# A change to a kernel

A Trainium2 kernel in raw Bass. Each change is traced through the code before it is run; then its result is given, and at the end why.

## The inputs

From the reference program:

~~~python
D_MODEL = 1024
BATCH = 1
SEQ = 1024
DEPTH = 2
GRID_W = 64
CTX_LEN = 256
N_MIXERS = 3
Q_BLOCK = 128
ROPE_THETA = 10000.0
NORM_EPS = 1e-6
GQA_HEAD_DIM = 128
GQA_HEADS = D_MODEL // GQA_HEAD_DIM
GQA_KV_HEADS = GQA_HEADS // 4
GQA_GROUP = GQA_HEADS // GQA_KV_HEADS
GQA_WIDTH = GQA_HEADS * GQA_HEAD_DIM
GQA_KV_WIDTH = GQA_KV_HEADS * GQA_HEAD_DIM
GQA_PROJ = 2 * GQA_WIDTH + 2 * GQA_KV_WIDTH
NA_HEAD_DIM = 64
NA_HEADS = D_MODEL // NA_HEAD_DIM
NA_WIDTH = NA_HEADS * NA_HEAD_DIM
NA_KH = 8
NA_KW = 16
NA_PROJ = 4 * NA_WIDTH
MLA_HEADS = 8
MLA_Q_LORA = 512
MLA_KV_LORA = 256
MLA_NOPE = 128
MLA_ROPE = 64
MLA_V = 128
MLA_WIDTH = MLA_HEADS * MLA_V
MLA_PROJ = MLA_Q_LORA + MLA_KV_LORA + MLA_ROPE + MLA_WIDTH
kernel_name = 'hybrid_gqa_natten_mla_prefix_dit'
_drawn_inputs = setup_inputs
def setup_inputs(seed: int = 0) -> dict:
    key = jax.random.key(seed)
    ks = jax.random.split(key, 24)
    f32 = jnp.float32
    D = D_MODEL
    n_a = len(range(0, DEPTH, N_MIXERS))
    n_b = len(range(1, DEPTH, N_MIXERS))
    n_c = len(range(2, DEPTH, N_MIXERS))
    def dense(k, shape):
        return jax.random.normal(k, shape, f32) * shape[-2] ** -0.5
    def gain(k, shape):
        return 1.0 + 0.05 * jax.random.normal(k, shape, f32)
    return {
        'x': jax.random.normal(ks[0], (BATCH, SEQ, D), f32),
        'c': jax.random.normal(ks[1], (BATCH, D), f32),
        'ctx': jax.random.normal(ks[2], (BATCH, CTX_LEN, D), f32),
        'c_ctx': jax.random.normal(ks[3], (D,), f32),
        'mod_w': 0.5 * dense(ks[4], (DEPTH, D, 3 * D)),
        'mod_b': 0.01 * jax.random.normal(ks[5], (DEPTH, 3 * D), f32),
        'norm_g': gain(ks[6], (DEPTH, D)),
        'final_g': gain(ks[7], (D,)),
        'ga_w_in': dense(ks[8], (n_a, D, GQA_PROJ)),
        'ga_q_g': gain(ks[9], (n_a, GQA_HEAD_DIM)),
        'ga_k_g': gain(ks[10], (n_a, GQA_HEAD_DIM)),
        'ga_w_out': dense(ks[11], (n_a, GQA_WIDTH, D)),
        'na_w_in': dense(ks[12], (n_b, D, NA_PROJ)),
        'na_rpb': 0.1 * jax.random.normal(ks[13], (n_b, NA_HEADS, 2 * NA_KH - 1, 2 * NA_KW - 1), f32),
        'na_w_out': dense(ks[14], (n_b, NA_WIDTH, D)),
        'mla_w_in': dense(ks[15], (n_c, D, MLA_PROJ)),
        'mla_q_g': gain(ks[16], (n_c, MLA_Q_LORA)),
        'mla_kv_g': gain(ks[17], (n_c, MLA_KV_LORA)),
        'mla_w_uq': dense(ks[18], (n_c, MLA_Q_LORA, MLA_HEADS * (MLA_NOPE + MLA_ROPE))),
        'mla_w_ukv': dense(ks[19], (n_c, MLA_KV_LORA, MLA_HEADS * (MLA_NOPE + MLA_V))),
        'mla_w_out': dense(ks[20], (n_c, MLA_WIDTH, D)),
    }
def setup_inputs(seed=0):
    import zlib
    import numpy as np
    out = dict(_drawn_inputs(seed))
    spreads = {}
    factors = {'ctx': 3.382, 'mod_b': 8.0, 'norm_g': 8.0, 'ga_q_g': 8.0, 'ga_k_g': 8.0, 'na_rpb': 8.0}
    for name, (base, spread) in spreads.items():
        noise = np.random.default_rng([zlib.crc32(name.encode()), seed]).standard_normal(out[name].shape)
        drawn = base * np.exp(spread * noise) if base else spread * noise
        out[name] = __import__('jax').numpy.asarray(drawn.astype(out[name].dtype))
    for name, factor in factors.items():
        out[name] = (out[name] * factor).astype(out[name].dtype)
    return out
~~~

## The kernel

This version passes the check below. Parts that the changes do not touch are left out, as marked.

~~~python
from contextlib import ExitStack, contextmanager
import numpy as np
import concourse.bass as bass
from concourse import mybir
ALU = mybir.AluOpType
ACT = mybir.ActivationFunctionType
F32 = mybir.dt.float32
F32R = mybir.dt.float32r
AX = mybir.AxisListType.X
P = 128
D = 1024
KT = D // P
NCTX, NLAT = 256, 1024
T = NCTX + NLAT
TT = T // P
CT = NCTX // P
GRID_W = 64
EPS = 1e-6
THETA = 10000.0
HD = 128
QH, KVH = 8, 2
GROUP = QH // KVH
NH, ND = 16, 64
# ... lines 24 to 29 left out
STRIP_KEYS = ROWS * KEY_W
KEY_ROWS = 12
LOCAL = KEY_ROWS * KEY_W
NKEYS = LOCAL + NCTX
# ... lines 34 to 41 left out
def rope_tables():
    nf = HD // 4
    inv = (np.float32(THETA) ** (-np.arange(nf, dtype=np.float32) / np.float32(nf))).astype(np.float32)
    t = np.arange(NLAT)
    row, col = (t // GRID_W).astype(np.float32), (t % GRID_W).astype(np.float32)
# ... lines 47 to 64 left out
class Core:
    BASE = 17 * 1024
    def __init__(self, nc, stack):
        self.nc, self.stack, self.top = nc, stack, stack
        self.free = []
        self.sems, self.old_sems = [], []
    def sb(self, name, shape, dt=F32):
        size = int(np.prod(shape[1:])) * 4
        size = (size + 63) // 64 * 64
        for r in self.free:
            if r[0] + size <= r[1]:
                at = r[0]
                r[0] += size
                return self.nc.alloc_sbuf_tensor_at(name, shape, dt, offset=at)
        raise ValueError(f"{name}: {size} bytes in {self.free}")
    def ps(self, name, shape):
        return self.stack.enter_context(self.nc.psum_tensor(name, shape, F32))
    def sem(self, name):
        self.sems.append(self.nc.alloc_semaphore(name=name))
        return self.sems[-1]
# ... lines 85 to 93 left out
        for sem in old:
# ... lines 95 to 103 left out
        self.stack, self.free = keep
    @contextmanager
    def place(self, *ranges):
        keep = self.free
        self.free = [[self.BASE + int(a * 1024), self.BASE + int(b * 1024)] for a, b in ranges]
        yield
# ... lines 110 to 161 stand in the diff
        self.loaded = [c.sem(f"fw_loaded{half}_{tag}") for half in range(2)]
        self.whi, self.wlo = c.sem(f"fw_hi_{tag}"), c.sem(f"fw_lo_{tag}")
    def load(self, sp, half):
        cols = slice(half * P, (half + 1) * P)
        sp.dma_start(self.wbuf[0][:, :, cols], self.w[:, self.col0 + half * P:self.col0 + (half + 1) * P]
                     .rearrange("(k p) n -> p k n", p=P)).then_inc(self.loaded[half], 16)
    def split(self, pool, half):
        raw, hi, lo = (b[:, :, half * P:(half + 1) * P] for b in self.wbuf)
        pool.wait_ge(self.loaded[half], 16)
        pool.tensor_copy(hi, raw).then_inc(self.whi, 1)
        pool.wait_ge(self.whi, half + 1)
        pool.tensor_tensor(lo, raw, hi, ALU.subtract).then_inc(self.wlo, 1)
        pool.wait_ge(self.wlo, half + 1)
class SideVectors:
    def __init__(self, c, io, consts, tag, mod, cols, banks, rows, bufs, halves):
        self.io, self.consts, self.mod, self.cols, self.banks = io, consts, mod, cols, banks
        self.row, self.w, self.halves = rows, bufs, halves
        self.loaded = [c.sem(f"wside_loaded{tag}_{i}") for i in range(len(bufs))]
        self.mm, self.rows, self.turned, self.colsd, self.gains = (c.sem(f"{x}{tag}") for x in (
            "side_mm", "side_rows", "side_turned", "side_cols", "side_gains"))
    def load(self, sp, g):
        half, n = g % 2, len(self.w)
        l, j, b = self.halves[g // 2]
        if g >= n:
            sp.wait_ge(self.mm, g - n + 1)
        at = j * D + b * 512
        sp.dma_start(self.w[g % n][:, :, :], self.io["mod_w"][l, half * 512:(half + 1) * 512, at:at + 512]
                     .rearrange("(k p) n -> p k n", p=P)).then_inc(self.loaded[g % n], 16)
    def product(self, pe, g):
        u, half, n = g // 2, g % 2, len(self.w)
        if half == 0 and u >= len(self.banks):
            pe.wait_ge(self.colsd, u + 1 - len(self.banks))
# ... lines 194 to 198 left out
        last.then_inc(self.mm, 1)
    def take_row(self, eng, u, copy):
        eng.wait_ge(self.mm, 2 * u + 2)
        if u >= len(self.row):
            eng.wait_ge(self.turned, u + 1 - len(self.row))
        copy(self.row[u % len(self.row)][:, :], self.banks[u % len(self.banks)][:, :]).then_inc(self.rows, 1)
    def turn(self, pe, u):
        pe.wait_ge(self.rows, u + 1)
        for m in range(4):
            last = pe.matmul(self.banks[u % len(self.banks)][:, 2 * m:2 * m + 2],
                             self.row[u % len(self.row)][:, m * P:(m + 1) * P],
                             self.consts["lane_sum"][:, :], start=True, stop=True)
        last.then_inc(self.turned, 1)
    def columns(self, dve, u):
        mod, cols = self.mod, self.cols
        l, j, b = self.halves[u]
        at = KT * j + 4 * b
        dve.wait_ge(self.turned, u + 1)
        dve.tensor_tensor(mod[:, l, at:at + 4, :],
                          self.banks[u % len(self.banks)][:, 0:8].rearrange("p (j s) -> p j s", s=2),
                          cols[:, 24 * l + at:24 * l + at + 4].unsqueeze(2).broadcast_to([P, 4, 2]),
                          ALU.add).then_inc(self.colsd, 1)
        if j == 1:
            dve.wait_ge(self.colsd, u + 1)
            for s in range(2):
                dve.scalar_tensor_tensor(out=mod[:, l, at:at + 4, s], in0=mod[:, l, at:at + 4, s], scalar=1.0,
                                         in1=cols[:, 48 + 8 * l + at - 8:48 + 8 * l + at - 4], op0=ALU.add,
                                         op1=ALU.mult).then_inc(self.gains, 1)
def norm_and_first_projections(c, io, consts, xt, hi, lo, mod, cols, first, wbuf, qk, kd, khi, klo, vhi, vlo, inv, q_split, w):
    nc = c.nc
    ident, ones, cs = consts["ident"], consts["ones"], consts["silu_cols"]
    raw, whi, wlo = wbuf
    NQK, N = QH + KVH, QH + KVH + KT
    G0, V0 = (QH + KVH + KVH) * HD, (QH + KVH) * HD
    RING = 6
    with c.scope(AREA_SCRATCH):
        work, stage = c.sb("qk_work", [P, 2, T]), c.sb("g_stage", [P, 2, T])
        with c.place(AREA_TABLES):
            cos, sin = c.sb("cos", [P, NLAT]), c.sb("sin", [P, NLAT])
        with c.place(AREA_TABLES):
# ... lines 239 to 246 stand in the diff
            side0, side_row, side1 = c.sb("wside_0", [P, 4, 512]), c.sb("side_row", [P, 512]), c.sb("wside_1", [P, 4, 512])
        with c.place((40, 80), (148, 156), (192, 200)):
            early = [c.sb(f"wearly_{i}", [P, 4, 512]) for i in range(7)]
# ... lines 250 to 265 stand in the diff
        silu, csd, vt = c.sem("silu_done"), c.sem("cs_done"), c.sem("vec_turned")
        taken = [c.sem("first_half_taken"), c.sem("second_half_taken")]
        selector, rows = consts["selector"], work[:, 0, 0:512]
        GROUPS = (2, 0, 1)
        sel_zero, selected = c.sem("sel_zeroed"), c.sem("sel_ready")
        rows_out, turned = c.sem("sum_rows_taken"), c.sem("sums_turned")
        loaded, w_hi, w_lo, mm = (c.sem(x) for x in ("w_loaded", "w_hi", "w_lo", "mm_done"))
        squared, summed = c.sem("qk_squared"), c.sem("qk_summed")
        gains, rooted, recd = c.sem("gain_ready"), c.sem("qk_rooted"), c.sem("qk_recip")
        spread, normed = c.sem("k_spread"), c.sem("k_normed")
# ... lines 276 to 281 left out
        def columns(n):
            return n * P if n < NQK else G0 + (n - NQK) * P
# ... lines 284 to 287 left out
        with c.block() as block:
            @block.sync
            def _(sp):
                sp.dma_start(vec[0:8, :], io["c"].rearrange("a (r p) -> (a r) p", p=P)).then_inc(s_vec, 16)
                sp.dma_start(vec[8:16, :], io["c_ctx"].rearrange("(r p) -> r p", p=P)).then_inc(s_vec, 16)
                sp.dma_start(vec2[0:48, :], io["mod_b"].rearrange("l (r p) -> (l r) p", p=P)).then_inc(s_vec, 16)
                sp.dma_start(vec2[48:64, :], io["norm_g"].rearrange("l (r p) -> (l r) p", p=P)).then_inc(s_vec, 16)
                sp.dma_start(vec2[64:65, :], io["ga_q_g"]).then_inc(s_vec, 16)
                sp.dma_start(vec2[65:66, :], io["ga_k_g"]).then_inc(s_vec, 16)
                for t in range(TT):
                    src = io["ctx"][0, t * P:(t + 1) * P] if t < CT else io["x"][0, (t - CT) * P:(t - CT + 1) * P]
                    sp.dma_start(xin[:, t, :], src).then_inc(s_x[t], 16)
                for g in range(2 * len(vectors.halves)):
                    if g == 4:
                        first.load(sp, 0)
                    vectors.load(sp, g)
                first.load(sp, 1)
                sp.dma_start(cos[:, :], io["cos"][:, NCTX:]).then_inc(tabs, 16)
                sp.dma_start(sin[:, :], io["sin"][:, NCTX:]).then_inc(tabs, 16)
                def weights(pair):
# ... lines 308 to 311 left out
                    at = columns(2 * pair)
                    sp.dma_start(raw[:, :, :], w[:, at:at + 256].rearrange("(k p) n -> p k n", p=P)).then_inc(loaded, 16)
                def swap(m):
                    if m < QH:
                        sp.wait_ge(summed, m + 1)
                    else:
                        sp.wait_ge(normed, 3 * (m - QH + 1))
                    for b in range(4):
                        f = b ^ 1
                        sp.dma_start(work[32 * b:32 * b + 32, m % 2, 0:NLAT],
                                     head(m)[32 * f:32 * f + 32, NCTX:]).then_inc(swapped[m % 2], 16)
                def store(m):
                    sp.wait_ge(g_out, m + 1)
                    sp.dma_start(io["gd"][m, :, :], stage[:, m % 2, :]).then_inc(g_stored[m % 2], 16)
                for n in range(N):
                    if n % 2 == 0 and n // 2 + 1 < N // 2:
                        weights(n // 2 + 1)
                    if n % 2 == 0 and n // 2 + 1 == N // 2:
# ... lines 330 to 338 stand in the diff
                    if n in (NQK, NQK + 1):
                        swap(n - NQK + QH)
                    if n >= NQK:
                        store(n - NQK)
                for s in range(2):
                    sp.wait_ge(g_stored[s], 16 * KT // 2)
            @block.tensor
            def _(pe):
                pe.wait_ge(cst, 3)
                pe.wait_ge(silu, 1)
# ... lines 349 to 355 stand in the diff
                        for k in range(4):
                            last = pe.transpose(tps[:, b, k * P:(k + 1) * P],
                                                xin[:, t, (4 * b + k) * P:(4 * b + k + 1) * P], ident[:, :])
                        last.then_inc(turned_x, 1)
                pe.wait_ge(csd, 3)
# ... lines 361 to 367 stand in the diff
                vectors.turn(pe, 1)
                for u in range(2, 4):
                    vectors.product(pe, 2 * u)
                    vectors.product(pe, 2 * u + 1)
                    vectors.turn(pe, u)
                def first_tile():
                    pe.wait_ge(first.wlo, 1)
# ... lines 375 to 381 stand in the diff
                                                 start=(k == 0 and mov is hi and stat is whi),
                                                 stop=(k == KT - 1 and stat is wlo))
                    last.then_inc(mm, 1)
                def tile(n):
                    s = n % 2
# ... lines 387 to 389 left out
                    else:
                        pe.wait_ge(w_lo, n - 1)
                        if n - 2 < NQK:
                            pe.wait_ge(squared, n - 1)
                        else:
                            pe.wait_ge(g_out, n - 1 - NQK)
                    for j, (a, width) in enumerate(ALL_CHUNKS):
                        acc = ps[:, 3 * s + j, 0:width]
                        for k in range(KT):
                            pe.matmul(acc, whi[:, k, ws], hi[:, k, a:a + width], start=(k == 0), stop=False)
                            pe.matmul(acc, whi[:, k, ws], lo[:, k, a:a + width], start=False, stop=False)
                            last = pe.matmul(acc, wlo[:, k, ws], hi[:, k, a:a + width], start=False, stop=(k == KT - 1))
# ... lines 402 to 411 left out
                    last.then_inc(mm, 1)
                def add_squares(m):
                    pe.wait_ge(squared, m + 1)
# ... lines 415 to 419 left out
                    last.then_inc(summed, 1)
                def turn_sums():
                    pe.wait_ge(rows_out, 2)
                    pe.wait_ge(beside.colsd, BESIDE)
# ... lines 424 to 428 left out
                def spread_keys(h, j):
                    pe.wait_ge(recd, 1)
                    if 3 * h + j:
                        pe.wait_ge(normed, 3 * h + j)
# ... lines 433 to 437 left out
                    last.then_inc(spread, 1)
# ... lines 439 to 442 left out
                for t in range(TT):
# ... lines 444 to 449 left out
                    for k in range(KT):
                        pe.matmul(acc, hi[:, k, tok], vwhi[:, k, :], start=(k == 0), stop=False)
                        pe.matmul(acc, hi[:, k, tok], vwlo[:, k, :], start=False, stop=False)
                        last = pe.matmul(acc, lo[:, k, tok], vwhi[:, k, :], start=False, stop=(k == KT - 1))
                    last.then_inc(vmm, 1)
            @block.scalar
            def _(act):
                def high(n):
                    act.wait_ge(loaded, 16 * (n // 2))
                    half = slice((n % 2) * P, (n % 2 + 1) * P)
                    act.copy(whi[:, :, half], raw[:, :, half]).then_inc(w_hi, 1)
                def take(m):
                    bank = 3 * (m % 2)
                    for j, (a, width) in enumerate(ALL_CHUNKS):
                        act.activation(head(m)[:, a:a + width], ps[:, bank + j, 0:width], ACT.Copy,
                                       scale=cols[:, 64:65] if m < QH else cols[:, 65:66])
                    if m >= 2:
                        act.wait_ge(done, m - 1)
                    for j, (a, width) in enumerate(ALL_CHUNKS):
                        last = act.activation(work[:, m % 2, a:a + width], ps[:, bank + j, 0:width], ACT.Square)
                    last.then_inc(squared, 1)
                def gate(m):
# ... lines 472 to 474 left out
                    for j, (a, width) in enumerate(ALL_CHUNKS):
                        last = act.activation(stage[:, m % 2, a:a + width], ps[:, bank + j, 0:width], ACT.Silu)
                    last.then_inc(g_out, 1)
                def key_high(h):
                    act.wait_ge(done, QH + h + 1)
# ... lines 480 to 496 stand in the diff
                    if n + 2 < N:
                        high(n + 2)
                    if n < NQK:
                        take(n)
                    else:
                        gate(n - NQK)
                    if n == NQK - 1:
                        act.wait_ge(summed, NQK)
                        act.copy(rows[0:64, :], sums[0:64, :]).then_inc(rows_out, 1)
                        act.copy(rows[64:96, 0:NCTX], sums[64:96, 0:NCTX]).then_inc(rows_out, 1)
                        act.wait_ge(turned, 1)
                        spots = rb[:, :].rearrange("p (b g) -> p b g", b=4)
                        act.activation(inv[:, :, CT:].rearrange("p m (g b) -> p b g m", g=2),
                                       spots[:, :, 0:64].rearrange("p b (g m) -> p b g m", g=2)[:, :, :, 0:NQK],
                                       ACT.Sqrt, bias=consts["eps"][:, :], scale=1.0 / HD)
                        act.activation(inv[:, :, 0:CT].rearrange("p m b -> p b m"), spots[:, 0:CT, 64:64 + NQK],
                                       ACT.Sqrt, bias=consts["eps"][:, :], scale=1.0 / HD).then_inc(rooted, 1)
# ... lines 514 to 516 left out
                    if n == N - 2:
# ... lines 518 to 520 left out
                        act.copy(vwhi[:, :, :], raw[:, :, :]).then_inc(vw_hi, 1)
                act.wait_ge(vw_lo, 1)
                act.wait_ge(done, 1)
                act.copy(q_split[0][:, NCTX:NCTX + 512], qk[:, 0, NCTX:NCTX + 512]).then_inc(q0h, 1)
                for t in range(TT):
                    act.wait_ge(vmm, t + 1)
                    act.copy(vhi[:, t, :], ps[:, t % RING, 0:256]).then_inc(v_hi, 1)
            @block.vector
            def _(dve):
                def low(n):
                    half = slice((n % 2) * P, (n % 2 + 1) * P)
                    dve.wait_ge(w_hi, n - 1)
                    dve.tensor_tensor(wlo[:, :, half], raw[:, :, half], whi[:, :, half], ALU.subtract).then_inc(w_lo, 1)
                def rotate(m):
                    r = work[:, m % 2, 0:NLAT]
                    dve.wait_ge(swapped[m % 2], landings(m))
                    dve.tensor_tensor(r, r, sin[:, :], ALU.mult).then_inc(sind, 1)
                    dve.wait_ge(sind, m + 1)
                    dve.wait_ge(cosd, m + 1)
                    dve.tensor_tensor(head(m)[:, NCTX:], head(m)[:, NCTX:], r, ALU.add).then_inc(done, 1)
                def normalise(h, j):
                    a, width = ALL_CHUNKS[j]
                    dve.wait_ge(spread, 3 * h + j + 1)
                    dve.tensor_tensor(kd[:, h, a:a + width], kd[:, h, a:a + width], rb[:, 0:width],
                                      ALU.mult).then_inc(normed, 1)
                dve.wait_ge(vt, 1)
                dve.tensor_copy(cs[:, :], small[:, 64:80]).then_inc(csd, 1)
                dve.tensor_copy(cols[:, :], small[:, 80:146]).then_inc(csd, 1)
                dve.wait_ge(csz, 1)
                dve.tensor_copy(consts["silu_pad"][:, :, 0:2], small[:, 64:80].rearrange("p (s k) -> p k s", s=2)
                                ).then_inc(csd, 1)
                dve.wait_ge(cst, 3)
# ... lines 553 to 578 stand in the diff
                    if 2 <= n < 2 + BESIDE:
                        beside.take_row(dve, n - 2, dve.tensor_copy)
                    if 2 <= n + 1 < N:
                        low(n + 1)
                    if 2 <= n < 2 + BESIDE:
                        beside.columns(dve, n - 2)
                    if n == NQK:
                        dve.wait_ge(rooted, 1)
                        dve.reciprocal(inv[:, :, :], inv[:, :, :]).then_inc(recd, 1)
                    if 1 <= n <= QH:
                        rotate(n - 1)
                    if n in (NQK + 1, NQK + 2):
                        for j in range(3):
                            normalise(n - NQK - 1, j)
                    if n in (NQK + 2, NQK + 3):
                        rotate(n - NQK - 2 + QH)
                for h in range(KVH):
                    dve.wait_ge(khd, h + 1)
                    dve.tensor_tensor(klo[:, h, :], kd[:, h, :], khi[:, h, :], ALU.subtract).then_inc(kld, 1)
                dve.wait_ge(vw_hi, 1)
                dve.tensor_tensor(vwlo[:, :, :], raw[:, :, :], vwhi[:, :, :], ALU.subtract).then_inc(vw_lo, 1)
                for s in range(2):
                    dve.wait_ge(g_stored[s], 16 * KT // 2)
                for t in range(TT):
                    dve.wait_ge(v_hi, t + 1)
                    dve.tensor_tensor(vlo[:, t, :], ps[:, t % RING, 0:256], vhi[:, t, :], ALU.subtract).then_inc(v_lo, 1)
            @block.gpsimd
            def _(pool):
                pool.memset(ones[:, :], 1.0).then_inc(cst, 1)
                pool.memset(ident[:, :], 0.0).then_inc(cst0, 1)
                pool.memset(consts["eps"][:, :], EPS).then_inc(cst, 1)
                pool.memset(consts["silu_pad"][:, :, :], 0.0).then_inc(csz, 1)
                pool.wait_ge(cst0, 1)
                pool.affine_select(out=ident[:, :], in_=ident[:, :], compare_op=ALU.not_equal, fill=1.0,
# ... lines 613 to 618 stand in the diff
                pool.memset(selector[:, 31:32], 1.0).then_inc(selected, 1)
                pool.wait_ge(tabs, 32)
                for m in range(NQK):
                    pool.wait_ge(swapped[m % 2], landings(m))
                    pool.tensor_tensor(head(m)[:, NCTX:], head(m)[:, NCTX:], cos[:, :], ALU.mult).then_inc(cosd, 1)
                pool.wait_ge(q0h, 1)
                pool.tensor_tensor(q_split[1][:, NCTX:NCTX + 512], qk[:, 0, NCTX:NCTX + 512], q_split[0][:, NCTX:NCTX + 512],
                                   ALU.subtract).then_inc(q0l, 1)
# ... lines 627 to 641 left out
def bias_space(sp, io, kind, spaced):
    shift = (0, -8, -16)[kind]
    for c in range(STRIP_W):
        k0 = (max(c - 8, 0), c, min(8 + c, 16))[kind]
        at = k0 + shift - c + GRID_W - 1
        sp.dma_start(io["bias_wide"][:, kind, c, :, k0:k0 + KW], io["bias"][:, :, at:at + KW]).then_inc(spaced, 16)
# ... lines 648 to 655 left out
GQA_N = len(GQA_TILES)
# ... lines 657 to 676 left out
def at_least(eng, sem, per, h, no):
    if isinstance(h, int) and per * h + no + 1 <= 0:
        return
    eng.wait_ge(sem, h * per + (no + 1))
def grouped_attention(c, io, consts, qk, khi, klo, vhi, vlo, inv_qk, q_split, wa, w_out):
# ... lines 682 to 686 left out
    with c.scope(AREA_H, (170, 171)):
# ... lines 688 to 694 left out
        inv = c.sb("inv_sums", [P, 256])
        mx, sums = c.sb("mx", [P, 5, 3]), c.sb("sums", [P, GQA_N, 3])
        top = c.sb("mx_raw", [P, 5])
        nm, tot, rec = c.sb("nm", [P, 5]), c.sb("tot", [P, GQA_N]), c.sb("rec", [P, GQA_N])
        S, TB, O = c.ps("S", [P, S_RING, 512]), c.ps("TB", [P, 2, 512]), c.ps("O", [P, 512])
# ... lines 700 to 702 left out
        totd, recd, gated, invd = c.sem("g_total"), c.sem("g_recip"), c.sem("g_gated"), c.sem("g_inv")
# ... lines 704 to 729 left out
        with c.block() as block:
# ... lines 731 to 751 left out
            def _(pe):
# ... lines 753 to 772 left out
                def product(h, kv, gr, second, k):
# ... lines 774 to 786 left out
                    hi, lo = (cthi, ctlo) if q >= 8 else (pthi[:, (q // 2) % 2, :, :], ptlo[:, (q // 2) % 2, :, :])
# ... lines 788 to 809 left out
            def _(dve):
# ... lines 811 to 814 left out
                def negmax(h, p):
# ... lines 816 to 819 left out
                    dve.tensor_scalar(nm[:, p % 5:p % 5 + 1], top[:, p % 5:p % 5 + 1], q_scale(h, p), -1.0,
                                      ALU.mult, ALU.mult).then_inc(nmd, 1)
                def reciprocal(h, gr):
                    q = (2 * gr) % GQA_N
                    n = len(key_chunks(q))
                    at_least(dve, expd, CHUNKS, h, chunk_no(2 * gr + 1, n - 1))
                    dve.tensor_reduce(tot[:, q:q + 2], sums[:, q:q + 2, 0:n], AX, ALU.add).then_inc(totd, 1)
                    at_least(dve, totd, GQA_GROUPS, h, gr)
                    dve.reciprocal(rec[:, q:q + 2], tot[:, q:q + 2]).then_inc(recd, 1)
                def low(h, p, k):
                    a, n = key_chunks(p)[k]
                    no = chunk_no(p, k)
                    at_least(dve, hid, CHUNKS, h, no)
                    hi, lo = pt(p)
                    blocks = slice(a // P, (a + n) // P)
                    dve.tensor_tensor(lo[:, blocks, :], TB[:, no % 2, 0:n].rearrange("p (b q) -> p b q", q=P),
                                      hi[:, blocks, :], ALU.subtract).then_inc(lod, 1)
# ... lines 837 to 865 left out
            def _(act):
# ... lines 867 to 870 left out
                def exps(h, p, k):
# ... lines 872 to 875 left out
                    act.activation(prob[:, p % 5, a:a + n], S[:, score_bank(p, k), 0:n], ACT.Exp,
                                   bias=nm[:, p % 5:p % 5 + 1],
                                   scale=q_scale(h - 1, p) if p < 0 else q_scale(h, p),
                                   accum_out=sums[:, p % GQA_N, k:k + 1]).then_inc(expd, 1)
                def high(h, p, k):
                    a, n = key_chunks(p)[k]
                    no = chunk_no(p, k)
                    at_least(act, td, CHUNKS, h, no)
                    if k == 0:
                        at_least(act, pvd, GQA_GROUPS, h, pt_user_before(p))
                    hi, _ = pt(p)
                    act.copy(hi[:, a // P:(a + n) // P, :],
                             TB[:, no % 2, 0:n].rearrange("p (b q) -> p b q", q=P)).then_inc(hid, 1)
# ... lines 889 to 943 left out
PSUM_BANKS = 8
def out_and_second_projections(c, io, consts, mod, qk, hi, lo, wa, w1, w_out, w, w_out1):
    nc = c.nc
    ORDER = [*range(CT, TT), *range(CT)]
    N = TT
# ... lines 949 to 954 left out
    with c.scope((152, 168)):
        o_hi = c.sb("o_hi", [P, 2, KT, P], F32R)
        gate, scaled = c.sb("gate_row", [P, D]), c.sb("h_rows", [P, KT, P])
    with c.scope((168, 171)):
        ss, root, inv = c.sb("x1_sums", [P, N]), c.sb("x1_root", [P, N]), c.sb("x1_inv", [P, N])
# ... lines 960 to 977 left out
    with c.scope():
        ps = c.ps("p2", [P, PSUM_BANKS, 512])
# ... lines 980 to 986 left out
        mm, td, x1d, sqd, rtd, rcd, xnd = (c.sem(x) for x in (
# ... lines 988 to 1006 left out
        def halves(ap, b):
# ... lines 1008 to 1015 left out
        def columns(n):
            kind, i = SEQ[n]
            return {"q": 0, "k": D, "g": 3 * D}[kind] + i * P
# ... lines 1019 to 1047 left out
        with c.block() as block:
            @block.sync
            def _(sp):
# ... lines 1051 to 1066 left out
                def weights(pair):
                    sp.wait_ge(w2l, 2 * pair)
                    at = columns(2 * pair)
# ... lines 1070 to 1080 left out
                def store(n, j=0):
# ... lines 1082 to 1089 left out
                    for low in range(2):
                        for a in range(2):
                            rows, other = slice(64 * low, 64 * low + 64), slice(64 * (1 - low), 64 * (1 - low) + 64)
# ... lines 1093 to 1096 left out
                            at = 2 * STRIP_KEYS + 256 * a if kind == "q" else STRIP_KEYS * a + 256 * (j - 1)
# ... lines 1098 to 1102 left out
                def v_store(u):
# ... lines 1104 to 1109 left out
                    for x in range(2):
                        row = 2 * (t - CT) + x
# ... lines 1112 to 1234 left out
            def _(act):
# ... lines 1236 to 1247 left out
                def norm(n):
# ... lines 1249 to 1251 left out
                    act.activation(root[:, n:n + 1], ss[:, n:n + 1], ACT.Sqrt, bias=consts["eps"][:, :],
                                   scale=1.0 / D).then_inc(rtd, 1)
                    act.wait_ge(rcd, n + 1)
                    act.activation(work(n), x_tile(n), ACT.Copy, scale=inv[:, n:n + 1]).then_inc(xnd, 1)
                def scale(n):
                    s = 1 if ORDER[n] < CT else 0
                    act.wait_ge(trd, n + 1)
                    if n:
                        act.wait_ge(lod, n)
                    for k in range(KT):
                        last = act.activation(scaled[:, k, :], ps[:, 4 + k // 4, (k % 4) * P:(k % 4 + 1) * P], ACT.Identity,
                                              scale=mod[:, 1, 8 + k, s:s + 1], bias=mod[:, 1, k, s:s + 1])
                    last.then_inc(scd, 1)
# ... lines 1265 to 1276 left out
                def high(n):
                    act.wait_ge(loaded, 16 * (n // 2))
                    if n >= 2:
                        act.wait_ge(mm2, n - 1)
                    half = slice((n % 2) * P, (n % 2 + 1) * P)
                    act.copy(whi[:, :, half], raw[:, :, half]).then_inc(w2h, 1)
                def out(n):
# ... lines 1284 to 1287 left out
                    if kind == "q":
                        slot = item(n) % 3
                        act.wait_ge(stored[slot], stored_by(item(n)))
                        for f, (bank, _, _) in enumerate(lanes(n)):
                            last = act.activation(placed(stage[:, slot, 0:NLAT], f), strips(ps[:, bank, :]), ACT.Copy,
                                                  scale=ND ** -0.5)
# ... lines 1294 to 1334 left out
            def _(dve):
# ... lines 1336 to 1353 left out
                def reciprocal(n):
                    dve.wait_ge(rtd, n + 1)
                    dve.reciprocal(inv[:, n:n + 1], root[:, n:n + 1]).then_inc(rcd, 1)
                def low(n):
                    dve.wait_ge(hid, n + 1)
                    dve.tensor_tensor(lo[:, :, tokens(n)], scaled[:, :, :], hi[:, :, tokens(n)], ALU.subtract).then_inc(lod, 1)
# ... lines 1360 to 1418 left out
            def _(pool):
                def high(n):
                    pool.wait_ge(scd, n + 1)
                    if 5 <= n:
                        pool.wait_ge(xs[n - 5], 16)
                    pool.tensor_copy(hi[:, :, tokens(n)], scaled[:, :, :]).then_inc(hid, 1)
# ... lines 1425 to 1445 left out
def neighbourhood_and_out(c, io, consts, w_hi, w_lo):
    nc = c.nc
    with c.scope((0, 139.5)):
# ... lines 1449 to 1451 left out
        bias = c.sb("bias_sets", [P, 3 * (2 * LOCAL + NCTX) + NCTX])
# ... lines 1453 to 1455 left out
        half, inv, o = (c.sb(f"n_{x}", [P, 256]) for x in ("half", "inv", "o"))
        x, work, gain = c.sb("x_strip", [P, D]), c.sb("x_work", [P, D]), c.sb("final_gain", [P, D])
        nm, sums, rec = c.sb("nnm", [P, 4]), c.sb("nsums", [P, 8]), c.sb("nrec", [P, 8])
        ss, root, rinv = c.sb("x2_sums", [P, 8]), c.sb("x2_root", [P, 8]), c.sb("x2_inv", [P, 8])
    with c.scope():
        S, TB = c.ps("nS", [P, 2, 512]), c.ps("nTB", [P, 2, 512])
# ... lines 1462 to 1465 left out
        qkd, mxd, expd, recd, td, hid, lod = (c.sem(x_) for x_ in (
# ... lines 1467 to 1476 left out
        SETS = 3
        def S_(a, n):
            return S[:, :, :].rearrange("p b n -> p (b n)")[:, a:a + n]
        def place(p):
            u = p // 4
            return u // PAIRS, u % PAIRS, (p // 2) % 2, p % 2, u % 2
# ... lines 1483 to 1490 left out
        def rows(a):
# ... lines 1492 to 1500 left out
        with c.block() as block:
            @block.sync
            def _(sp):
                def bias_in(gr):
# ... lines 1505 to 1507 left out
                    at = NCTX + gr % SETS * (2 * LOCAL + NCTX)
# ... lines 1509 to 1536 left out
            def _(pe):
                def scores(p):
# ... lines 1539 to 1545 left out
                    at = 2 * STRIP_KEYS + 256 * a + f * P
# ... lines 1547 to 1563 left out
                def product(gr, second):
                    _, _, a, _, slot = place(2 * gr)
                    hi, lo = (t[:, gr % 2, :, :].rearrange("p j q -> p (j q)") for t in (pthi, ptlo))
                    to = O[:, gr % 2, 0:256]
                    if not second:
# ... lines 1569 to 1572 left out
                        for r in range(2):
                            at = (2 * gr + r) % 8
# ... lines 1575 to 1613 left out
            def _(act):
                def exps(p):
                    act.wait_ge(mxd, p + 1)
                    pr = prob[:, p % 3, :]
                    act.activation(pr, pr, ACT.Exp, scale=-1.0, bias=nm[:, p % 4:p % 4 + 1],
                                   accum_out=sums[:, p % 8:p % 8 + 1]).then_inc(expd, 1)
                def high(p, k):
                    _, _, _, f, _ = place(p)
                    _, n, j = turns(f, k)
                    act.wait_ge(td, 2 * p + k + 1)
                    if k == 0 and f == 0 and p // 2 >= 2:
                        act.wait_ge(pvd, p // 2 - 1)
                    act.copy(pthi[:, p // 2 % 2, j:j + 2 * n - 1:2, :],
                             TB[:, k, 0:n * P].rearrange("p (b q) -> p b q", q=P)).then_inc(hid, 1)
# ... lines 1628 to 1640 left out
                    act.activation(root[:, tile:tile + 1], ss[:, tile:tile + 1], ACT.Sqrt, bias=consts["eps"][:, :],
                                   scale=1.0 / D).then_inc(rtd, 1)
# ... lines 1643 to 1681 left out
                def reciprocal(p):
                    dve.wait_ge(expd, p + 1)
                    dve.reciprocal(rec[:, p % 8:p % 8 + 1], sums[:, p % 8:p % 8 + 1]).then_inc(recd, 1)
                def low(p, k):
                    _, _, _, f, _ = place(p)
                    _, n, j = turns(f, k)
                    dve.wait_ge(hid, 2 * p + k + 1)
                    to = slice(j, j + 2 * n - 1, 2)
                    dve.tensor_tensor(ptlo[:, p // 2 % 2, to, :], TB[:, k, 0:n * P].rearrange("p (b q) -> p b q", q=P),
                                      pthi[:, p // 2 % 2, to, :], ALU.subtract).then_inc(lod, 1)
# ... lines 1692 to 1757 left out
            consts = {"ident": c.sb("ident", [P, P]), "ones": c.sb("ones", [P, 1]), "eps": c.sb("eps", [P, 1]),
                      "silu_cols": c.sb("silu_cols", [P, 16]), "silu_pad": c.sb("silu_pad", [P, KT, 32]),
                      "lane_sum": c.sb("lane_sum", [P, 2]), "selector": c.sb("selector", [P, 63])}
            mod, cols = c.sb("mod", [P, 2, 24, 2]), c.sb("cols", [P, 66])
# ... lines 1762 to 1774 left out
            hi, lo = c.sb("h_hi", [P, KT, T], F32R), c.sb("h_lo", [P, KT, T], F32R)
        with c.scope(AREA_X):
            xt = c.sb("xt", [P, KT, T])
# ... lines 1778 to 1825 left out
~~~

## The check

Each version is built for the chip and then run in the instruction-level simulator with its race detector on. The run must end, and the outputs must be finite and agree with the reference within bounds. A version can fail by a data race, a semaphore race, a deadlock, NaN or inf, wrong values, a read of memory that it has not written, or a refusal by the build. The simulator fills memory that was never written with NaN and refuses most reads of bytes that still belong to an earlier tile. The race detector takes semaphore waits and drains, with what follows from them, as order. Queue order serves between TensorE's matmuls and transposes, except in the row-tile case below; on another engine it does not order a compute instruction's write after an earlier compute instruction's read, whatever the distance. It also counts as data races, when nothing orders them, two engines on one PSUM bank and 32-partition quadrant, reads included; two matmuls from different row tiles of one tiling mode into one bank and quadrant; and two Pool instructions in which different Q7 cores both read or both write the same 16 partitions, the cores being counted from each operand's start partition. A wait on an engine's compute instruction covers its earlier compute instructions. Most reads of SBUF or PSUM bytes last written under another tensor's name are refused, padding included.

## Change 1, to the kernel above

~~~diff
--- before.py
+++ after.py
@@ -110,52 +110,40 @@
         self.free = keep
 class NormSteps:
     PARTS = [(0, NCTX, 1), (NCTX, NLAT, 0)]
-    def __init__(self, c, consts, l, xt, hi, lo, mod, sums, t_, rb):
-        self.consts, self.l, self.xt, self.hi, self.lo, self.mod, self.sums = consts, l, xt, hi, lo, mod, sums
-        self.t_, self.rb = t_, rb
-        self.root, self.inv = c.sb(f"root{l}", [P, TT]), c.sb(f"inv{l}", [P, TT])
-        self.summed, self.rooted, self.recd, self.spread = (
-            c.sem(f"{x}{l}") for x in ("summed", "rooted", "recip_done", "inv_spread"))
-        self.scaled, self.his, self.los = (c.sem(f"{x}{l}") for x in ("scaled", "h_hi", "h_lo"))
-    def roots(self, act):
-        act.wait_ge(self.summed, 1)
-        act.activation(self.root[:, :], self.sums, ACT.Sqrt, bias=self.consts["eps"][:, :],
+    SLOTS = 3
+    HIGH = ("act", "dve", "pool", "act", "dve", "pool", "act", "dve")
+    def __init__(self, c, consts, xin, sq, xt, hi, lo, mod, t_):
+        self.consts, self.xin, self.sq, self.xt, self.hi, self.lo, self.mod, self.t_ = consts, xin, sq, xt, hi, lo, mod, t_
+        self.sums, self.root, self.inv = (c.sb(f"x_{x}", [P, TT]) for x in ("sums", "root", "inv"))
+        self.squared, self.rooted, self.recd, self.normed = (c.sem(f"x_{x}") for x in ("squared", "rooted", "recip", "normed"))
+        self.rows, self.los = c.sem("h_rows_done"), c.sem("h_lo")
+        self.his = {x: c.sem(f"h_hi_{x}") for x in ("act", "dve", "pool")}
+    def root_of(self, act, t):
+        if t:
+            act.wait_ge(self.squared, t)
+        act.activation(self.sq[:, :], self.xin[:, t, :], ACT.Square, accum_out=self.sums[:, t:t + 1]).then_inc(self.squared, 1)
+        act.wait_ge(self.squared, t + 1)
+        act.activation(self.root[:, t:t + 1], self.sums[:, t:t + 1], ACT.Sqrt, bias=self.consts["eps"][:, :],
                        scale=1.0 / D).then_inc(self.rooted, 1)
-    def reciprocals(self, dve):
-        dve.wait_ge(self.rooted, 1)
-        dve.reciprocal(self.inv[:, :], self.root[:, :]).then_inc(self.recd, 1)
-    def spread_inverses(self, pe):
-        pe.wait_ge(self.recd, 1)
-        for t in range(TT):
-            at = t * P + (512 - NCTX if t >= CT else 0)
-            last = pe.transpose(self.rb[:, at // 512, at % 512:at % 512 + P],
-                                self.inv[:, t:t + 1].broadcast_to([P, P]), self.consts["ident"][:, :])
-        last.then_inc(self.spread, 1)
-    def high_parts(self, act, vectors):
-        for k in range(KT):
-            if k % 4 == 0:
-                act.wait_ge(vectors.colsd, 2 * (k // 4) + 2)
-            if k in (1, 2):
-                vectors.take_row(act, k + 1, act.copy)
-            for j, (a, n, s) in enumerate(self.PARTS):
-                act.wait_ge(self.scaled, 2 * k + j + 1)
-                act.activation(self.hi[:, k, a:a + n], self.t_[:, k % 2, a:a + n], ACT.Identity,
-                               bias=self.mod[:, self.l, k, s:s + 1]).then_inc(self.his, 1)
-    def scale(self, dve, k):
-        rb = self.rb.rearrange("p a n -> p (a n)")
-        for j, (a, n, s) in enumerate(self.PARTS):
-            if k >= 2:
-                dve.wait_ge(self.los, 2 * (k - 2) + j + 1)
-            dve.scalar_tensor_tensor(out=self.t_[:, k % 2, a:a + n], in0=self.xt[:, k, a:a + n],
-                                     scalar=self.mod[:, self.l, 8 + k, s:s + 1],
-                                     in1=rb[:, 512 * j:512 * j + n],
-                                     op0=ALU.mult, op1=ALU.mult).then_inc(self.scaled, 1)
+    def normalise(self, dve, t):
+        dve.wait_ge(self.rooted, t + 1)
+        dve.reciprocal(self.inv[:, t:t + 1], self.root[:, t:t + 1]).then_inc(self.recd, 1)
+        dve.wait_ge(self.recd, t + 1)
+        dve.tensor_scalar(self.xin[:, t, :], self.xin[:, t, :], self.inv[:, t:t + 1], None, ALU.mult).then_inc(self.normed, 1)
+    def row(self, act, k):
+        if k >= self.SLOTS:
+            act.wait_ge(self.los, k - self.SLOTS + 1)
+        for a, n, s in self.PARTS:
+            last = act.activation(self.t_[:, k % self.SLOTS, a:a + n], self.xt[:, k, a:a + n], ACT.Identity,
+                                  scale=self.mod[:, 0, 8 + k, s:s + 1], bias=self.mod[:, 0, k, s:s + 1])
+        last.then_inc(self.rows, 1)
+    def high(self, eng, name, copy, k):
+        eng.wait_ge(self.rows, k + 1)
+        copy(self.hi[:, k, :], self.t_[:, k % self.SLOTS, :]).then_inc(self.his[name], 1)
     def low(self, dve, k):
-        for j, (a, n, s) in enumerate(self.PARTS):
-            dve.wait_ge(self.his, 2 * k + j + 1)
-            dve.scalar_tensor_tensor(out=self.lo[:, k, a:a + n], in0=self.t_[:, k % 2, a:a + n],
-                                     scalar=self.mod[:, self.l, k, s:s + 1], in1=self.hi[:, k, a:a + n],
-                                     op0=ALU.add, op1=ALU.subtract).then_inc(self.los, 1)
+        name = self.HIGH[k]
+        dve.wait_ge(self.his[name], self.HIGH[:k + 1].count(name))
+        dve.tensor_tensor(self.lo[:, k, :], self.t_[:, k % self.SLOTS, :], self.hi[:, k, :], ALU.subtract).then_inc(self.los, 1)
 class FirstWeights:
     def __init__(self, c, tag, w, col0, wbuf):
         self.w, self.col0, self.wbuf = w, col0, wbuf
@@ -239,8 +227,8 @@
             vwhi, vwlo = c.sb("v_w_hi", [P, KT, 256], F32R), c.sb("v_w_lo", [P, KT, 256], F32R)
         with c.place(AREA_H):
             xin = c.sb("xin", [P, TT, D])
-        with c.place((120, 130)):
-            t_ = c.sb("scaled", [P, 2, T])
+        with c.place((120, 135)):
+            t_ = c.sb("scaled", [P, NormSteps.SLOTS, T])
         with c.place((120, 130)):
             sq = c.sb("x_squares", [P, D])
         with c.place((130, 148)):
@@ -250,16 +238,16 @@
         with c.place((156, 160)):
             early_rows = [c.sb(f"early_row{i}", [P, 512]) for i in range(2)]
         with c.place((200, 203.5)):
-            vec, vec2, x_sums = c.sb("vec_rows", [P, P]), c.sb("vec_rows2", [P, P]), c.sb("x_sums", [P, TT])
+            vec, vec2 = c.sb("vec_rows", [P, P]), c.sb("vec_rows2", [P, P])
             ps, sums, rb = c.ps("pp", [P, RING, 512]), c.ps("qk_sums", [P, 512]), c.ps("k_inv_spread", [P, 512])
-            norm = NormSteps(c, consts, 0, xt, hi, lo, mod, x_sums[:, :], t_, ps[:, 3:6, :])
+            norm = NormSteps(c, consts, xin, sq, xt, hi, lo, mod, t_)
         tps, small = ps[:, 0:2, :], ps[:, 2, :]
         vectors = SideVectors(c, io, consts, "a", mod, cols, [sums, rb], early_rows, early + [side1],
                               [(0, 1, 0), (0, 0, 0), (0, 1, 1), (0, 0, 1)])
         beside = SideVectors(c, io, consts, "b", mod, cols, [rb], [side_row], [side0, side1],
                              [(1, j, b) for j in range(3) for b in range(2)] + [(0, 2, 0), (0, 2, 1)])
         BESIDE = len(beside.halves)
-        squared_x, turned_x = c.sem("x_squared"), c.sem("x_turned")
+        turned_x = c.sem("x_turned")
         cst, cst0 = c.sem("const_ready"), c.sem("const_zeroed")
         s_vec, s_x = c.sem("vec_loaded"), [c.sem(f"x_loaded{t}") for t in range(TT)]
         csz, lane = c.sem("silu_pad_zeroed"), c.sem("lane_sum_ready")
@@ -330,9 +318,10 @@
                         sp.wait_ge(w_lo, N - 2)
                         sp.dma_start(raw[:, :, :], w[:, V0:V0 + 256].rearrange("(k p) n -> p k n", p=P)).then_inc(loaded, 16)
                     if n < BESIDE:
+                        if n == 0:
+                            sp.wait_ge(norm.los, KT)
+                            sp.wait_ge(vectors.mm, 2 * len(vectors.halves))
                         beside.load(sp, 2 * n)
-                        if n == 0:
-                            sp.wait_ge(vectors.mm, 2 * len(vectors.halves))
                         beside.load(sp, 2 * n + 1)
                     if n < QH:
                         swap(n)
@@ -349,7 +338,7 @@
                 pe.transpose(small[:, 64:80], vec[0:16, :], ident[0:16, 0:16])
                 pe.transpose(small[:, 80:146], vec2[0:66, :], ident[0:66, 0:66]).then_inc(vt, 1)
                 for t in range(TT):
-                    pe.wait_ge(s_x[t], 16)
+                    pe.wait_ge(norm.normed, t + 1)
                     for b in range(2):
                         if t:
                             pe.wait_ge(taken[b], t)
@@ -361,7 +350,6 @@
                 pe.wait_ge(lane, 1)
                 vectors.product(pe, 0)
                 vectors.product(pe, 1)
-                norm.spread_inverses(pe)
                 vectors.turn(pe, 0)
                 vectors.product(pe, 2)
                 vectors.product(pe, 3)
@@ -375,7 +363,7 @@
                     for b in range(2):
                         pe.wait_ge(taken[b], TT)
                     for k in range(KT):
-                        pe.wait_ge(norm.los, 2 * k + 2)
+                        pe.wait_ge(norm.los, k + 1)
                         for stat, mov in ((whi, hi), (whi, lo), (wlo, hi)):
                             for j, (a, width) in enumerate(ALL_CHUNKS):
                                 last = pe.matmul(ps[:, j, 0:width], stat[:, k, 0:P], mov[:, k, a:a + width],
@@ -480,17 +468,25 @@
                     act.copy(khi[:, h, :], kd[:, h, :]).then_inc(khd, 1)
                 act.wait_ge(s_vec, 16 * 6)
                 act.activation(vec[0:16, :], vec[0:16, :], ACT.Silu).then_inc(silu, 1)
-                for t in range(TT):
-                    act.wait_ge(turned_x, 2 * t + 1)
-                    act.copy(xt[:, 0:4, t * P:(t + 1) * P],
-                             tps[:, 0, :].rearrange("p (k q) -> p k q", k=4)).then_inc(taken[0], 1)
-                    if t:
-                        act.wait_ge(squared_x, t)
-                    act.activation(sq[:, :], xin[:, t, :], ACT.Square, accum_out=x_sums[:, t:t + 1]).then_inc(squared_x, 1)
-                act.wait_ge(squared_x, TT)
-                act.sem_inc(norm.summed, 1)
-                norm.roots(act)
-                norm.high_parts(act, vectors)
+                for t in range(TT + 2):
+                    if t < TT:
+                        act.wait_ge(s_x[t], 16)
+                        norm.root_of(act, t)
+                    if t >= 2:
+                        act.wait_ge(turned_x, 2 * (t - 2) + 1)
+                        act.copy(xt[:, 0:4, (t - 2) * P:(t - 1) * P],
+                                 tps[:, 0, :].rearrange("p (k q) -> p k q", k=4)).then_inc(taken[0], 1)
+                act.wait_ge(taken[0], TT)
+                act.wait_ge(taken[1], TT)
+                for k in range(KT):
+                    if k % 4 == 0:
+                        act.wait_ge(vectors.colsd, 2 * (k // 4) + 2)
+                        act.wait_ge(vectors.gains, 2 * (k // 4) + 2)
+                    if k in (1, 2):
+                        vectors.take_row(act, k + 1, act.copy)
+                    norm.row(act, k)
+                    if norm.HIGH[k] == "act":
+                        norm.high(act, "act", act.copy, k)
                 act.wait_ge(gains, 1)
                 for n in range(N):
                     act.wait_ge(mm, n + 1)
@@ -553,26 +549,22 @@
                 dve.tensor_reduce(consts["lane_sum"][:, :], ident[:, :].rearrange("p (a b) -> p b a", b=32)[:, 0:2, :],
                                   AX, ALU.add).then_inc(lane, 1)
                 dve.wait_ge(csd, 3)
-                for t in range(TT):
-                    dve.wait_ge(turned_x, 2 * t + 2)
-                    dve.tensor_copy(xt[:, 4:8, t * P:(t + 1) * P],
-                                    tps[:, 1, :].rearrange("p (k q) -> p k q", k=4)).then_inc(taken[1], 1)
-                vectors.take_row(dve, 0, dve.tensor_copy)
-                norm.reciprocals(dve)
-                vectors.columns(dve, 0)
-                vectors.take_row(dve, 1, dve.tensor_copy)
-                dve.wait_ge(norm.spread, 1)
-                dve.wait_ge(vectors.gains, 2)
-                norm.scale(dve, 0)
-                vectors.columns(dve, 1)
-                for k in range(1, KT):
-                    if k == 4:
-                        dve.wait_ge(vectors.gains, 4)
-                    norm.scale(dve, k)
-                    norm.low(dve, k - 1)
-                    if k in (2, 3):
-                        vectors.columns(dve, k)
-                norm.low(dve, KT - 1)
+                for t in range(TT + 2):
+                    if t < TT:
+                        norm.normalise(dve, t)
+                    if t >= 2:
+                        dve.wait_ge(turned_x, 2 * (t - 2) + 2)
+                        dve.tensor_copy(xt[:, 4:8, (t - 2) * P:(t - 1) * P],
+                                        tps[:, 1, :].rearrange("p (k q) -> p k q", k=4)).then_inc(taken[1], 1)
+                for u in range(2):
+                    vectors.take_row(dve, u, dve.tensor_copy)
+                    vectors.columns(dve, u)
+                for k in range(KT):
+                    if norm.HIGH[k] == "dve":
+                        norm.high(dve, "dve", dve.tensor_copy, k)
+                    norm.low(dve, k)
+                    if k in (1, 2):
+                        vectors.columns(dve, k + 1)
                 dve.tensor_scalar(cols[:, 64:65], cols[:, 64:65], HD ** -0.5, None, ALU.mult).then_inc(gains, 1)
                 dve.wait_ge(tabs, 32)
                 for n in range(N):
@@ -613,6 +605,9 @@
                                    base=0, pattern=[[-1, P]], channel_multiplier=1).then_inc(cst, 1)
                 pool.wait_ge(cst, 3)
                 first.split(pool, 0)
+                for k in range(KT):
+                    if norm.HIGH[k] == "pool":
+                        norm.high(pool, "pool", pool.tensor_copy, k)
                 first.split(pool, 1)
                 pool.memset(selector[:, :], 0.0).then_inc(sel_zero, 1)
                 pool.wait_ge(sel_zero, 1)
~~~

### Trace

1. The diff, hunk by hunk.
   - `NormSteps` is rewritten: `t_` gets `SLOTS = 3`. The class now makes `x_sums`, `x_root`, `x_inv` and the semaphores `squared`, `rooted`, `recd`, `normed`, `rows`, `los` and three `his`.
   - `t_` grows to [P,3,T] at (120,135). `x_sums` moves into the class. `squared_x` goes.
   - SP waits for `norm.los` KT and `vectors.mm` 8 before `beside.load(sp, 0)`.
   - PE waits `normed` instead of `s_x`. `spread_inverses` goes. The first tile waits `los` k+1.
   - ACT has a skewed loop over TT+2, then rows and its highs. DVE has a skewed loop, `take_row`/`columns`, then highs and lows. Pool takes highs 2 and 5 between the two splits.

2. Space. `t_` takes 3·1280·4 = 15360 bytes, exactly the 15 KiB of (120,135). `side0` is 8 KiB from 130, `side_row` is 138–140, `side1` is 140–148. Slot 2 (130–135) therefore lies on `side0`. At (200,203.5), `vec` and `vec2` take 1024 bytes and three [P,10] tensors take 64 each, 1216 in all, as before.

3. Can the DMA into `side0` meet slot 2? `beside.load(sp, 0)` is the first writer of `side0`; `vectors` uses `early + [side1]` only. SP now waits `norm.los` ≥ 8 first. Low 7 waits `his["dve"]` ≥ 3, and every earlier low waited for its own high, which waited for its row. All writes and reads of slot 2 (rows 2 and 5) precede that DMA. `beside.load(sp, 1)` writes `side1` after `vectors.mm` 8, so g=7's read has ended.

4. `sq` (120–124) lies under slot 0 (120–125). Row 0 overwrites bytes that Square t=9 wrote. `root_of` waits `squared` ≥ 10 at t=9 before its Sqrt, and row 0 follows on that queue. That wait orders it.

5. The input loop. At t=0, ACT waits `s_x[0]`, squares with the accumulator, waits `squared` ≥ 1, and takes the root. DVE waits `rooted` 1, writes `inv` column 0, waits `recd` 1 and scales `xin` in place; `inv` is a pointer scalar, and the wait answers the stale same-engine read that the Trainium skill's VectorE page reports. ACT's read of `xin` ended before `rooted`. PE transposes after `normed` 1, whose chain includes the DMA.
   At t=2, ACT does root 2 and then waits `turned_x` 1; DVE does tile 2 and then waits `turned_x` 2. In its loop PE needs only `normed` 1 for those. At t=11, ACT waits `turned_x` 19 and DVE waits 20; PE's tile 9 needs `normed` 10 and `taken` 9, both given earlier. No circle.
   ACT reads bank 0 and DVE bank 1. PE refills each only after `taken[b]` ≥ t, so no two engines share a bank.

6. Does `hi` overwrite live `xin`? ACT waits `taken[0]` and `taken[1]` ≥ 10 before row 0. That implies all 20 groups of transposes, all normalisations and all squares have finished. DVE high 1 and Pool high 2 wait `rows` 2 and 3, so they inherit this. The same waits make both halves of `xt` visible to `row`.

7. Modulation columns. Units are (0,1,0) → 8..11, (0,0,0) → 0..3, (0,1,1) → 12..15, (0,0,1) → 4..7. At k=0 ACT waits `colsd` 2 and `gains` 2, which covers 0..3 and the finished gains 8..11. At k=4 it waits 4 and 4, covering 4..7 and 12..15. DVE's writes of unit 2 touch other bytes than rows 1 to 3 read.

8. Can the side vectors lock up? DVE's `take_row` 0 needs `mm` 2 and `columns` 0 needs `turned` 1. Then `take_row` 1 needs `mm` 4 and `columns` 1 needs `turned` 2. PE product 4 needs `colsd` 1. ACT at k=1 takes row 2 on `mm` 6 and `turned` 1. PE turns it. DVE, after low 1, does `columns` 2 on `turned` 3.
   Low 1 needs row 1 from ACT, which follows `take_row` 2; that needs nothing from DVE beyond `columns` 1. ACT at k=2 takes row 3 on `mm` 8 and `turned` 2; product 6 needs `colsd` 2, already there. DVE low 2 needs Pool's high 2 and `rows` 3, then `columns` 3 on `turned` 4. ACT at k=3 needs `los` 1, and at k=4 `colsd` 4, which DVE gives after low 2. Acyclic.

9. Two engines raise `vectors.rows`: DVE twice, ACT twice. ACT's first raise follows `mm` 6, issued by PE after `turn(1)` had waited `rows` 2. So PE's waits for 1 and 2 can only be met by DVE's.

10. Slot reuse. Row 3 waits `los` 1, row 5 waits `los` 3, row 7 waits `los` 5. Low 2 waited Pool's high 2, so Pool's read of slot 2 has ended before row 5. The counts per name: act 1,2,3 at k=0,3,6; dve 1,2,3 at k=1,4,7; pool 1,2 at k=2,5. All match `HIGH[:k + 1].count(name)`, and each semaphore has one raiser. ACT high 0 waits `rows` 1 on its own queue.

11. `lo` against the early weights. `AREA_H` is not printed. If `lo` is on 40–80, row k is at 40+5k and `early[i]` at 40+8i. Low 0 and low 1 touch `early[0]` and `early[1]`, read by products 0 and 1, finished at `mm` 4. Low 2 and later follow `columns` 2, where `turned` ≥ 3 covers products 0 to 5. `early[5]` and `early[6]` are outside 40–80. This holds.

12. The first tile waits `los` k+1, one increment per k now. Its banks 0 and 1 are free after `taken` TT. `rb` on banks 3–5 has no reader left. Pool's split 1 waits on another engine only for `loaded[1]`, issued by SP before any new wait, and Pool's highs need nothing from SP's later queue. SP's `weights(1)` has waits that are left out; nothing in the norm depends on them.

13. Legality. `activation` with pointer scale and bias, and `tensor_scalar` with a None second scalar, are forms the file already uses. A copy from F32 into F32R on DVE reads and writes SBUF; the same copy is used on ACT and Pool. On its DVE rounding the Trainium skill does not say, and `lo` is the subtraction from what `hi` holds. Pool's operands are all SBUF with start partition 0, so each core keeps its own partitions.

14. Values. Normalising rows by token before the transpose, then multiplying by the gain and adding the shift, equals the former product. Later printed functions do not take `xt`, so its changed contents reach only this norm.

15. The riskiest new access is the DMA into `side0` over slot 2 of `t_`, closed by `sp.wait_ge(norm.los, KT)`. Next is the DVE copy into F32R. No fault was found; the forecast is that the version passes, the remaining doubt lying in left-out lines.

Verdict before the run: it passes the check (chance of passing: 88 in 100).

### Result

The version failed with a data race.

~~~text
RaceCondition: Single-core race (core 0)
READ(eps_51) without proper synchronization with prior op WRITE(eps_51) which is Pool instruction #7, but this READ is only synchronized with Pool instructions through #4.
Prior Instruction I-2811 :  PL Memset out=[dt.float32@eps_51_set:[[1, 128], [1, 1]]] mode=Const constant=897988541  update:S[const_ready]++1
Current Instruction I-2235 : ACT Activation wait:S[x_squared]>=1 out=[dt.float32@x_root_101_set:[[10, 128], [1, 1]]] in=[dt.float32@x_sums_100_set:[[10, 128], [1, 1]], dt.float32@eps_51_set:[[1, 128], [1, 1]], 0.0009765625, 0] func=ActivationFunctionType.Sqrt  update:S[x_rooted]++1
~~~

## Trying a fix

The ACT Sqrt, which waits `x_squared` ≥ 1 and writes `x_root`, reads `eps` as its bias. The prior write is Pool's `pool.memset(consts["eps"][:, :], EPS)`, instruction #7, which raises `const_ready`; ACT is ordered only after Pool's #4. Before the change the single Sqrt came after ACT's waits on `turned_x`, and PE's transposes came after `pe.wait_ge(cst, 3)`, so `eps` was covered through PE. The new loop calls `norm.root_of(act, 0)` after `s_vec` and `s_x[0]` alone: both are DMA counts from SP, and `squared` is ACT's own. The first `turned_x` wait comes at t=2. A repair that keeps `eps` as the Sqrt's bias has to order ACT after the Pool memset before root 0. The printed Pool code raises `cst` three times, for `ones`, `eps` and `ident`, so the wait for 3 that PE and DVE already make covers `eps` for ACT. One wait before the loop also covers the later Sqrts. `normalise` reads no Pool constant, and PE and DVE keep their own waits.

~~~diff
--- before.py
+++ after.py
@@ -469,4 +469,5 @@
                 act.wait_ge(s_vec, 16 * 6)
                 act.activation(vec[0:16, :], vec[0:16, :], ACT.Silu).then_inc(silu, 1)
+                act.wait_ge(cst, 3)
                 for t in range(TT + 2):
                     if t < TT:
~~~

With `cst` ≥ 3 met, every Pool instruction up to `affine_select` is ordered before ACT's first Sqrt, `eps` included. Pool raises the three counts before it waits on `first` or `norm.rows`, and needs nothing from ACT for them, so no circle arises. No space or count changes. The remaining risk is a second race in the new schedule, for instance over left-out placements of `lo` or `xt`, which the early stop hid; the printed orders look closed. Chance of passing: 84 in 100.

The patched version passed the check.

The run confirms that one `act.wait_ge(cst, 3)` ends the race and that no second fault stood behind it in the simulator; the patched version was not run on a chip. The patch cures the fault and keeps the whole change. It holds slightly more than the bias read: `Square` 0 now also waits for `eps`, and the third count also covers `ident`, which ACT's printed lines do not read. No other printed place needs the same mend.

## Why change 1 failed

The rule that decides the case is the checker's: an access is ordered by semaphore waits and drains and what follows from them. The Trainium skill's big-picture page agrees that engines synchronise only through semaphores and that unsynchronised access to one memory is a real hazard. In the new loop roots 0, 1 and 2 all came before ACT's first wait on `turned_x`. A chip could read a stale `eps`. How often the DMA waits would hide this was not run.

The trace in hindsight. Step 5 is where the race was missed. It says ACT "waits `squared` ≥ 1, and takes the root" and then follows `xin`, `inv` and the PSUM banks. The Sqrt's bias operand was never traced to its writer. Step 13 looked at pointer scale and bias only as a legal form, so it did not close the gap either.

The order that step 5 sets out already has ACT reaching root 0 before any `turned_x` wait, though the step draws nothing from it. Listing the waits lost with the removed ACT block, in which `turned_x` stood before `norm.roots(act)`, and comparing ACT's printed prologue with the waits for `cst` 3 on PE, DVE and Pool would have exposed the inherited order.

Step 15 ranked the DMA over slot 2 and the F32R copy as the riskiest places, and its forecast that the version passes was false. The counts in steps 3, 7 and 10 hold on recount. The patched version, the same code plus one wait, passed, which agrees with those steps for the simulator only.

To carry over. When a change moves an instruction ahead of a wait on another engine, trace every operand, including constant bias tiles, to its writer, and check that a wait still reaches that write before the first use.
